# A change to a kernel

A Trainium2 kernel in Tile. Each change is traced through the code before it is run; then its result is given, and at the end why.

## The inputs

From the reference program:

~~~python
D_MODEL = 1024
BATCH = 1
SEQ = 256
DEPTH = 2
HEAD_DIM = 64
A_HEADS = 8
IDX_HEADS = 4
IDX_DIM = 64
TOPK_MAX = 256
B_HEADS = 4
B_VDIM = 2 * HEAD_DIM
D_A = A_HEADS * HEAD_DIM
D_B = B_HEADS * B_VDIM
FFN_HIDDEN = -(-8 * D_MODEL // (3 * 256)) * 256
ROPE_THETA = 10000.0
EPS = 1e-6
DENSE_Q_BLOCK = 128
SPARSE_Q_BLOCK = 32
POS_OFFSET_MAX = 4096
IN_WIDTHS = (D_A, D_A, D_A,
             IDX_HEADS * IDX_DIM, IDX_DIM, IDX_HEADS,
             B_HEADS * 2 * HEAD_DIM, B_HEADS * 2 * HEAD_DIM, D_B,
             2 * D_MODEL)
D_IN = sum(IN_WIDTHS)
kernel_name = "hybrid_dsa_diffattn_gated_swiglu"
_drawn_inputs = setup_inputs
def setup_inputs(seed: int = 0) -> dict:
    key = jax.random.key(seed)
    ks = jax.random.split(key, 20)
    f32 = jnp.float32
    def dense(k, shape, fan_in):
        return jax.random.normal(k, shape, f32) * (fan_in ** -0.5)
    def gain(k, shape):
        return 1.0 + 0.02 * jax.random.normal(k, shape, f32)
    x = jax.random.normal(ks[0], (BATCH, SEQ, D_MODEL), f32)
    offset = jax.random.randint(ks[1], (BATCH, 1), 0, POS_OFFSET_MAX, dtype=jnp.int32)
    positions = (offset + jnp.arange(SEQ, dtype=jnp.int32)[None, :]).astype(jnp.int32)
    return {
        "x": x,
        "positions": positions,
        "attn_norm": gain(ks[2], (DEPTH, D_MODEL)),
        "w_in": dense(ks[3], (DEPTH, D_MODEL, D_IN), D_MODEL),
        "gate_bias": 0.1 * jax.random.normal(ks[4], (DEPTH, 2 * D_MODEL), f32),
        "a_q_norm": gain(ks[5], (DEPTH, HEAD_DIM)),
        "a_k_norm": gain(ks[6], (DEPTH, HEAD_DIM)),
        "idx_k_norm": gain(ks[7], (DEPTH, IDX_DIM)),
        "b_q_norm": gain(ks[8], (DEPTH, HEAD_DIM)),
        "b_k_norm": gain(ks[9], (DEPTH, HEAD_DIM)),
        "diff_lambda": 0.1 * jax.random.normal(ks[10], (DEPTH, 4, HEAD_DIM), f32),
        "b_subln": gain(ks[11], (DEPTH, B_VDIM)),
        "w_up_a": dense(ks[12], (DEPTH, D_A, D_MODEL), D_A),
        "w_up_b": dense(ks[13], (DEPTH, D_B, D_MODEL), D_B),
        "w_out": dense(ks[14], (DEPTH, D_MODEL, D_MODEL), D_MODEL),
        "ffn_norm": gain(ks[15], (DEPTH, D_MODEL)),
        "w_ffn_in": dense(ks[16], (DEPTH, D_MODEL, 2 * FFN_HIDDEN), D_MODEL),
        "w_ffn_out": dense(ks[17], (DEPTH, FFN_HIDDEN, D_MODEL), FFN_HIDDEN),
    }
def setup_inputs(seed=0):
    import zlib
    import numpy as np
    out = dict(_drawn_inputs(seed))
    spreads = {}
    factors = {'a_q_norm': 8.0,
     'a_k_norm': 8.0,
     'idx_k_norm': 3.534,
     'b_q_norm': 3.821,
     'b_k_norm': 3.76,
     'b_subln': 3.839}
    for name, (base, spread) in spreads.items():
        noise = np.random.default_rng([zlib.crc32(name.encode()), seed]).standard_normal(out[name].shape)
        drawn = base * np.exp(spread * noise) if base else spread * noise
        out[name] = __import__('jax').numpy.asarray(drawn.astype(out[name].dtype))
    for name, factor in factors.items():
        out[name] = (out[name] * factor).astype(out[name].dtype)
    return out
~~~

## The kernel

This version passes the check below.

~~~python
import math
from contextlib import ExitStack
import numpy as np
import concourse.bass as bass
import concourse.tile as tile
from concourse import mybir
from concourse._compat import with_exitstack
F32 = mybir.dt.float32
F32R = mybir.dt.float32r
I32 = mybir.dt.int32
AF = mybir.ActivationFunctionType
ALU = mybir.AluOpType
AX = mybir.AxisListType
PSUM = bass.MemoryType.PSUM
P = 128
S = 256
D = 1024
DEPTH = 2
NT = S // P
FF = 2816
NFO = FF // 256
TAIL = 3
EPS = 1e-6
TOPK = S // 4
NEG = -1.0e30
MARK = -3.0e38
CUT = -1.0e37
A_Q, A_K, A_V = 0, 512, 1024
IDX = 1536
IDXW = 256 + 64 + 4
B_Q, B_K, B_V = IDX + IDXW, IDX + IDXW + 512, IDX + IDXW + 1024
GATE = IDX + IDXW + 1536
LAM_INIT = [0.8 - 0.6 * math.exp(-0.3 * l) for l in range(DEPTH)]
KIND = {"aq": 0, "ak": 1, "ik": 2, "bq": 3, "bk": 4}
DIST = 0
RING = 4
RAWS = 8
PARTS = 1
T2K = 17
BEHIND = -150
STEPS_A = (3, 5, 6, 9, 10, 12)
STEPS_B = (2, 3, 4, 6, 7, 8)
A_AT, B_AT = (1, 7), (1, 3)
QK_T, IX_T, SC_AT = 4, 4, 1
WARM = 4
MT_AT, FI_AT = 3, 3
WO = ((0, 0, 0), (0, 1, 0), (0, 0, 1), (1, 0, 0), (1, 1, 0), (0, 1, 1), (1, 0, 1), (1, 1, 1))
BLOCKS = ("ak", "gA0", "aq", "av", "bk", "gA1", "bq", "bv", "gB0", "uA", "gB1", "uB")
def unit_order():
    o = [("ix", 0), ("ix", 1)]
    def blk(n):
        o.extend([(n, 0), (n, 1)])
    for n in BLOCKS:
        blk(n)
    o.extend([("wo", i) for i in range(4)])
    for s in range(NFO):
        blk(f"fi{s}")
        if 0 < s <= NFO - TAIL:
            o.append(("fo", s - 1))
    o.extend([("fo", s) for s in range(NFO - TAIL, NFO)])
    return o
ORDER = unit_order()
PACKED = [u for u in ORDER if u[0] != "ix"]
@with_exitstack
def tile_trunk(ctx, tc, x, positions, wpk, widx, gnorm, gbias, gqk, dlam, subln, const, invf, out):
    nc = tc.nc
    cp = ctx.enter_context(tc.tile_pool(name="cp", bufs=1))
    wp = ctx.enter_context(tc.tile_pool(name="wp", bufs=1))
    pp = ctx.enter_context(tc.tile_pool(name="pp", bufs=1))
    tp = ctx.enter_context(tc.tile_pool(name="tp", bufs=2))
    sp = ctx.enter_context(tc.tile_pool(name="sp", bufs=6))
    ps = ctx.enter_context(tc.tile_pool(name="ps", bufs=4, space=PSUM))
    def small(w, name, tag=None, bufs=6):
        return sp.tile([P, w], F32, name=name, tag=tag or f"s{w}", bufs=bufs)
    def t2k(shape, name, dt=F32):
        return tp.tile(shape, dt, name=name, tag="t2k", bufs=T2K)
    def b8(shape, name, dt=F32):
        return pp.tile(shape, dt, name=name, tag="b8", bufs=5)
    def bank(name):
        return ps.tile([P, 512], F32, name=name, tag="ps", bufs=8)
    seq, uidx = [], {}
    for l in range(DEPTH):
        n = 0
        for nm in ORDER:
            uidx[(l,) + nm] = len(seq)
            if nm[0] == "ix":
                seq.append((widx[l, nm[1]], 4 * IDXW))
            else:
                seq.append((wpk[l, n], 2048))
                n += 1
    ready, split = [], [0]
    def split_half(prio=0):
        i, j = divmod(split[0], 2)
        split[0] += 1
        src, w = seq[i]
        c = slice(j * (w // 2), (j + 1) * (w // 2))
        with tc.high_priority(offset=prio):
            if j == 0:
                ready.append([wp.tile([P, 2048], F32R, name=f"w{h}{i}", tag="w" + h, bufs=RING) for h in "hl"])
            hi, lo = ready[i]
            raw = wp.tile([P, 1024], F32, name=f"raw{i}{j}", tag="raw", bufs=RAWS)[:, :w // 2]
            nc.sync.dma_start(raw, src[:, c])
            n = w // 2 // PARTS
            for k in range(PARTS):
                c = slice(j * (w // 2) + k * n, j * (w // 2) + (k + 1) * n)
                piece = raw[:, k * n:(k + 1) * n]
                nc.scalar.activation(hi[:, c], piece, AF.Copy)
                nc.vector.tensor_tensor(lo[:, c], piece, hi[:, c].bitcast(F32), ALU.subtract)
    def ensure(k):
        while split[0] < 2 * min(k + 1, len(seq)):
            split_half(BEHIND)
    def unit(l, name, i, kc, w):
        u = uidx[(l, name, i)]
        ensure(u + DIST)
        return [a[:, :kc * w].rearrange("p (a b) -> p a b", a=kc) for a in ready[u]]
    clock = {"q": 0, "n": 0}
    pend = []
    def later(d, fn):
        clock["n"] += 1
        pend.append((clock["q"] + d, clock["n"], fn))
    def tick():
        clock["q"] += 1
        while True:
            due = sorted([p for p in pend if p[0] <= clock["q"]], key=lambda p: p[:2])
            if not due:
                return
            pend.remove(due[0])
            due[0][2]()
    def thread(steps, start):
        for i, s in steps:
            later(start + i, s)
    def drain():
        while pend:
            tick()
    def mm3(acc, stat, mov, first, last):
        (sh, sl), (mh, ml) = stat, mov
        nc.tensor.matmul(acc, lhsT=sh, rhs=mh, start=first, stop=False)
        nc.tensor.matmul(acc, lhsT=sh, rhs=ml, start=False, stop=False)
        nc.tensor.matmul(acc, lhsT=sl, rhs=mh, start=False, stop=last)
    def tok(xT, kc, t):
        return [a[:, kc, t * P:(t + 1) * P] for a in xT]
    def transposes(b, src, chunks):
        for j, c in enumerate(chunks):
            nc.tensor.transpose(b[:, j * P:(j + 1) * P], src[:, c * P:(c + 1) * P], ident)
    xs = [cp.tile([P, D], F32, name=f"x{t}") for t in range(NT)]
    for c in range(2):
        nc.sync.dma_start(xs[0][:, 512 * c:512 * c + 512], x[0, :P, 512 * c:512 * c + 512])
    cst = cp.tile([P, 3 * P], F32, name="cst")
    ident, cb = cst[:, :P], cst[:, P:3 * P]
    mhalf = cp.tile([P, 8], F32, name="mhalf")
    nc.gpsimd.memset(mhalf, -0.5)
    def row(src, r, c, name):
        a = t2k([P, 512], name)
        nc.sync.dma_start(a, src[r:r + 1, 512 * c:512 * c + 512].to_broadcast([P, 512]))
        return a
    def gain_row(r, name):
        return [row(gnorm, r, c, f"{name}{c}") for c in range(2)]
    junk = cp.tile([P, 512], F32, name="junk")
    def rsqrt(dst, src, n):
        w = dst.shape[-1]
        nc.gpsimd.tensor_scalar(dst, src, 1.0 / n, EPS, ALU.mult, ALU.add)
        nc.gpsimd.tensor_tensor(dst, dst, mhalf[:, :w], ALU.pow)
    def hilo(dh, dl_, src):
        nc.scalar.activation(dh, src, AF.Copy)
        nc.vector.tensor_tensor(dl_, src, dh.bitcast(F32), ALU.subtract)
    def heads(v, n):
        return v.rearrange("p (h d) -> p h d", h=n)
    def halves(v):
        return v.rearrange("p h (two d) -> p h two d", two=2)
    def new_norm(name, g):
        return {"h": {}, "g": g, "name": name, "ss": {},
                "T": (b8([P, 8, S], name + "Th", F32R), b8([P, 8, S], name + "Tl", F32R))}
    def norm_half(N, t, c):
        if t not in N["ss"]:
            N["ss"][t] = small(2, f"{N['name']}ss{t}")
        cs = slice(512 * c, 512 * c + 512)
        nc.scalar.activation(junk, xs[t][:, cs], AF.Square, accum_out=N["ss"][t][:, c:c + 1])
    def norm_sum(N, t):
        N["r", t] = r = small(1, f"{N['name']}r{t}")
        ss = N["ss"][t]
        nc.gpsimd.tensor_tensor(r, ss[:, 0:1], ss[:, 1:2], ALU.add)
        rsqrt(r, r, D)
    def norm_scale(N, t):
        r = N["r", t]
        for c in range(2):
            cs = slice(512 * c, 512 * c + 512)
            N["h"][t, c] = t2k([P, 512], f"{N['name']}h{t}{c}")
            nc.vector.scalar_tensor_tensor(N["h"][t, c], xs[t][:, cs], r, N["g"][c], ALU.mult, ALU.mult)
    def norm_T(N, t):
        for g in range(2):
            b = bank(f"{N['name']}T{t}{g}")
            transposes(b, N["h"][t, g], range(4))
            hilo(*[a[:, 4 * g:4 * g + 4, t * P:(t + 1) * P] for a in N["T"]], heads(b, 4))
    def consts_in(l):
        gq = t2k([P, 512], f"gq{l}")[:, :320].rearrange("p (a b) -> p a b", a=5)
        nc.sync.dma_start(gq, gqk[l:l + 1, :].to_broadcast([P, 320]).rearrange("p (a b) -> p a b", a=5))
        sb = cp.tile([P, 1], F32, name=f"sb{l}")
        nc.sync.dma_start(sb, subln[l:l + 1, :].rearrange("o p -> p o"))
        dl = t2k([P, 512], f"dl{l}")
        nc.sync.dma_start(dl[:, :256], dlam[l:l + 1, :].to_broadcast([P, 256]))
        return gq, dl, sb
    with tc.manual_schedule(engines={mybir.EngineType.DVE, mybir.EngineType.Activation}):
        idle = t2k([P, 512], "idle")
        nc.vector.memset(idle, 0.0)
        warm = bank("warm")
        for _ in range(WARM):
            nc.tensor.matmul(warm, lhsT=idle[:, :P], rhs=idle, start=True, stop=True)
        posi = cp.tile([P, NT], I32, name="posi")
        nc.scalar.dma_start(posi, positions.rearrange("o (t p) -> p (o t)", p=P))
        ivf = cp.tile([P, 32], F32, name="ivf")
        nc.scalar.dma_start(ivf, invf.to_broadcast([P, 32]))
        nc.gpsimd.dma_start(ident, const[:, :P])
        nc.gpsimd.dma_start(cb, const[:, P:])
        NA = new_norm("a0", gain_row(0, "ga0"))
        for c in range(2):
            norm_half(NA, 0, c)
        norm_sum(NA, 0)
        C1 = 6.28125
        C2 = 0.00193023681640625
        C3 = 2.0 * math.pi - C1 - C2
        MAGIC = 12582912.0
        posf = cp.tile([P, NT], F32, name="posf")
        nc.vector.tensor_copy(posf, posi)
        rr = t2k([P, 512], "angle")
        ang, k, r = rr[:, :128], rr[:, 128:256], rr[:, 256:384]
        for t in range(NT):
            nc.vector.tensor_scalar(ang[:, 64 * t:64 * t + 32], ivf, posf[:, t:t + 1], None, ALU.mult)
            nc.vector.tensor_copy(ang[:, 64 * t + 32:64 * t + 64], ang[:, 64 * t:64 * t + 32])
        kv = k.rearrange("p (t two d) -> p two t d", t=NT, two=2)
        av = ang.rearrange("p (t two d) -> p two t d", t=NT, two=2)
        for j, turn in ((0, 0.25), (1, 0.0)):
            nc.vector.tensor_scalar(kv[:, j], av[:, j], 1.0 / (2.0 * math.pi), turn, ALU.mult, ALU.add)
        nc.vector.tensor_scalar(k, k, MAGIC, None, ALU.add)
        nc.vector.tensor_scalar(k, k, MAGIC, None, ALU.subtract)
        nc.vector.scalar_tensor_tensor(r, k, -C1, ang, ALU.mult, ALU.add)
        nc.vector.scalar_tensor_tensor(r, k, -C2, r, ALU.mult, ALU.add)
        nc.vector.scalar_tensor_tensor(r, k, -C3, r, ALU.mult, ALU.add)
        rv = r.rearrange("p (t two d) -> p two t d", t=NT, two=2)
        nc.vector.tensor_scalar(rv[:, 0], rv[:, 0], math.pi / 2, None, ALU.add)
        nc.vector.tensor_scalar(r, r, 3.1415925, -3.1415925, ALU.min, ALU.max)
        pl = cp.tile([P, NT, 2, 64], F32, name="plain")
        nc.scalar.activation(pl[:, :, :, 32:], r.rearrange("p (t two d) -> p t two d", t=NT, two=2), AF.Sin)
        nc.gpsimd.tensor_copy(pl[:, :, 0, :32], pl[:, :, 0, 32:])
        nc.gpsimd.tensor_scalar(pl[:, :, 1, :32], pl[:, :, 1, 32:], -1.0, None, ALU.mult)
        plain = [pl[:, t] for t in range(NT)]
        norm_scale(NA, 0)
        split_half()
        norm_T(NA, 0)
        split_half()
        for c in range(2):
            nc.sync.dma_start(xs[1][:, 512 * c:512 * c + 512], x[0, P:, 512 * c:512 * c + 512])
        split_half()
        for c in range(2):
            norm_half(NA, 1, c)
        norm_sum(NA, 1)
        split_half()
        C0 = consts_in(0)
        norm_scale(NA, 1)
    def layer_consts(l, gq, dl, sb):
        nc.gpsimd.tensor_scalar(sb, sb, 1.0 - LAM_INIT[l], None, ALU.mult)
        tabs = []
        for t in range(NT):
            cg = pp.tile([P, 5, 64], F32, name=f"cg{l}{t}", tag=f"cg{t}")
            sg = pp.tile([P, 5, 64], F32, name=f"sg{l}{t}", tag=f"sg{t}")
            nc.gpsimd.tensor_tensor(cg, gq, plain[t][:, 0:1, :].to_broadcast([P, 5, 64]), ALU.mult)
            gv = gq.rearrange("p a (two d) -> p a two d", two=2)
            for half in range(2):
                nc.gpsimd.tensor_tensor(
                    sg[:, :, 32 * half:32 * half + 32], gv[:, :, 1 - half, :],
                    plain[t][:, 1:2, 32 * half:32 * half + 32].to_broadcast([P, 5, 32]), ALU.mult)
            tabs.append((cg, sg))
        dv = dl[:, :256].rearrange("p (a two d) -> p a two d", a=2, two=2)
        pr = heads(dl[:, 256:384], 2)
        nc.vector.tensor_tensor(pr, dv[:, :, 0, :], dv[:, :, 1, :], ALU.mult)
        e2 = cp.tile([P, 2], F32, name=f"e2{l}")
        nc.vector.tensor_reduce(e2, pr, AX.X, ALU.add)
        nlam = cp.tile([P, 1], F32, name=f"nlam{l}")
        def lam():
            tc.keep_in_program_order(nc.scalar.activation(e2, e2, AF.Exp))
            nc.vector.tensor_tensor(nlam, e2[:, 1:2], e2[:, 0:1], ALU.subtract)
            nc.vector.tensor_scalar(nlam, nlam, -LAM_INIT[l], None, ALU.add)
        return tabs, sb, nlam, lam
    lays = [layer_consts(0, *C0), None]
    def rope(dst, src, cg, sg, n, name):
        b = t2k([P, 512], name + "b")[:, :n * 64]
        nc.vector.tensor_tensor(dst, src, cg[:, None, :].to_broadcast([P, n, 64]), ALU.mult)
        nc.vector.tensor_tensor(halves(heads(b, n)), halves(src)[:, :, ::-1, :],
                                halves(sg[:, None, :].to_broadcast([P, n, 64])), ALU.mult)
        nc.vector.tensor_tensor(dst, dst, heads(b, n), ALU.add)
    def qk_finish(acc, l, t, kind, dst, rq=None):
        name = f"{kind}{l}{t}"
        cg, sg = lays[l][0][t]
        i = KIND[kind]
        r = small(8, name + "r") if rq is None else rq
        for h in range(8):
            nc.scalar.activation(junk[:, 64 * h:64 * h + 64], acc[:, 64 * h:64 * h + 64], AF.Square,
                                 accum_out=r[:, h:h + 1])
        rsqrt(r, r, 64)
        if rq is None:
            src = t2k([P, 512], name + "xn")
            nc.vector.tensor_tensor(heads(src, 8), heads(acc, 8), r[:, :, None].to_broadcast([P, 8, 64]), ALU.mult)
        else:
            src = acc
            nc.vector.tensor_scalar(r, r, 0.125, None, ALU.mult)
        q = t2k([P, 512], name + "q")
        rope(heads(q, 8), heads(src, 8), cg[:, i, :], sg[:, i, :], 8, name)
        def fin():
            b = bank(name + "T")
            transposes(b, q, range(4))
            nc.scalar.activation(dst(), heads(b, 4), AF.Copy)
        later(QK_T, fin)
    def idx_finish(acc, l, t, I):
        name = f"ix{l}{t}"
        cg, sg = lays[l][0][t]
        iw = I["iw"][t]
        nc.vector.tensor_scalar(iw, acc[:, 320:324], 0.5, None, ALU.mult)
        r = small(1, name + "r")
        nc.scalar.activation(junk[:, :64], acc[:, 256:320], AF.Square, accum_out=r)
        rsqrt(r, r, 64)
        q = t2k([P, 512], name + "q")
        rope(heads(q[:, :256], 4), heads(acc[:, :256], 4), plain[t][:, 0, :], plain[t][:, 1, :], 4, name)
        kn = q[:, 384:448]
        nc.vector.tensor_scalar(kn, acc[:, 256:320], r, None, ALU.mult)
        rope(heads(q[:, 256:320], 1), heads(kn, 1), cg[:, 2, :], sg[:, 2, :], 1, name + "k")
        nc.vector.tensor_copy(q[:, 320:384], q[:, 256:320])
        def fin():
            b = bank(name + "T")
            transposes(b, q, range(3))
            nc.scalar.activation(I["iqT"][t], heads(b[:, :256], 2), AF.Copy)
            nc.scalar.activation(I["ikT"][:, t * P:(t + 1) * P], b[:, 256:384], AF.Copy)
            later(SC_AT, lambda: indexer(l, t, I))
        later(IX_T, fin)
    def indexer(l, t, I):
        K = (t + 1) * P
        o = S - K
        name = f"sc{l}{t}"
        iqT, ikT, iw, nb = I["iqT"][t], I["ikT"], I["iw"][t], I["nb"][t]
        w = nb[:, :K]
        d = [bank(f"{name}d{j}") for j in range(2)]
        for pr in range(2):
            for j in range(2):
                nc.tensor.matmul(d[j][:, pr * S:pr * S + K], lhsT=iqT[64 * j:64 * j + 64, pr, :],
                                 rhs=ikT[64 * j:64 * j + 64, :K], start=True, stop=True)
        for j in range(2):
            rd = t2k([P, 512], f"{name}r{j}")
            dv = heads(d[j], 2)[:, :, :K]
            rv = heads(rd, 2)[:, :, :K]
            nc.scalar.activation(rv, dv, AF.Relu, scale=0.125)
            for pr in range(2):
                prev = cb[:, o:o + K] if pr == 0 and j == 0 else w
                nc.vector.scalar_tensor_tensor(w, rv[:, pr, :], iw[:, 2 * pr + j:2 * pr + j + 1], prev,
                                               ALU.mult, ALU.add)
        for _ in range(TOPK // 8):
            m8 = small(8, name + "m8", "m8", 2)
            nc.vector.max(m8, w)
            nc.vector.match_replace(w, m8, w, MARK)
        nc.vector.tensor_scalar(w, w, CUT, NEG, ALU.is_gt, ALU.mult)
        if t == 0:
            nc.vector.tensor_tensor(w, w, cb[:, o:o + K], ALU.min)
    def qk(st, name, qT, kT, c, K):
        st["d"] = [bank(f"{name}l{j}") for j in range(2)]
        for i in range(2):
            for j in range(2):
                nc.tensor.matmul(st["d"][j][:, i * S:i * S + K], lhsT=qT[64 * j:64 * j + 64, c + i, :],
                                 rhs=kT[64 * j:64 * j + 64, c + i, :K], start=True, stop=True)
    def exps(st, name, c, K, bias, s, rq):
        i = c % 2
        m = t2k([P, 512], name + "m")
        mx = small(2, name + "x", "mx")
        for j in range(2):
            nc.vector.tensor_tensor_reduce(m[:, j * S:j * S + K], st["d"][j][:, i * S:i * S + K], bias, 1.0, MARK,
                                           ALU.add, ALU.max, accum_out=mx[:, j:j + 1])
        r = rq[:, 2 * c:2 * c + 2]
        nc.vector.scalar_tensor_tensor(mx, mx, -1.0, r, ALU.mult, ALU.mult)
        for j in range(2):
            nc.scalar.activation(m[:, j * S:j * S + K], m[:, j * S:j * S + K], AF.Exp, bias=mx[:, j:j + 1],
                                 scale=r[:, j:j + 1], accum_out=s[:, j:j + 1])
        return m
    def pair_steps(STEPS, st, first, exp_fn, T_fn, pv_fn, fin):
        return [
            (0, lambda: (first(), st["qk"](0), exp_fn(0), exp_fn(1))),
            (STEPS[0], lambda: T_fn(0)),
            (STEPS[1], lambda: (T_fn(1), pv_fn(0))),
            (STEPS[2], lambda: (st["qk"](2), exp_fn(2), exp_fn(3), pv_fn(1))),
            (STEPS[3], lambda: T_fn(2)),
            (STEPS[4], lambda: (T_fn(3), pv_fn(2))),
            (STEPS[5], lambda: (pv_fn(3), fin())),
        ]
    def attn_a(l, t, q, kT, v, nb, yT, rq):
        K = (t + 1) * P
        n = t + 1
        st = {"e": {}, "eT": {}}
        def first():
            st["pv"] = bank(f"Apv{l}{t}")
            st["s"] = small(8, f"As{l}{t}", "As", 2)
        st["qk"] = lambda c: qk(st, f"A{l}{t}{c}", q[t], kT, c, K)
        def exp_fn(c):
            st["e"][c] = exps(st, f"A{l}{t}{c}", c, K, nb[:, :K], st["s"][:, 2 * c:2 * c + 2], rq)
        def T_fn(c):
            b = bank(f"A{l}{t}{c}T")
            e = st["e"].pop(c)
            for j in range(2):
                for k in range(n):
                    nc.tensor.transpose(b[:, (n * j + k) * P:(n * j + k + 1) * P],
                                        e[:, j * S + k * P:j * S + k * P + P], ident)
            eT = t2k([P, 512], f"A{l}{t}{c}eT")
            nc.scalar.activation(eT[:, :2 * K], b[:, :2 * K], AF.Copy)
            st["eT"][c] = eT
        def pv_fn(c):
            eT = st["eT"].pop(c)
            for j in range(2):
                h = 2 * c + j
                for k in range(n):
                    nc.tensor.matmul(st["pv"][:, 64 * h:64 * h + 64],
                                     lhsT=eT[:, (n * j + k) * P:(n * j + k + 1) * P],
                                     rhs=v[:, k, 64 * h:64 * h + 64], start=(k == 0), stop=(k == n - 1))
        def fin():
            r = small(8, f"Ar{l}{t}")
            nc.vector.reciprocal(r, st["s"])
            y = t2k([P, 512], f"Ay{l}{t}")
            nc.vector.tensor_tensor(heads(y, 8), heads(st["pv"], 8), r[:, :, None].to_broadcast([P, 8, 64]), ALU.mult)
            def yt():
                b = bank(f"AyT{l}{t}")
                transposes(b, y, range(4))
                hilo(*[a[:, :, t * P:(t + 1) * P] for a in yT], heads(b, 4))
            later(2, yt)
        return pair_steps(STEPS_A, st, first, exp_fn, T_fn, pv_fn, fin)
    def attn_b(l, t, q, kT, v, yT, rq):
        K = (t + 1) * P
        n = t + 1
        o = S - K
        st = {"e": {}, "eT": {}}
        _, sb, nlam, _ = lays[l]
        def first():
            st["pv"] = bank(f"Bpv{l}{t}")
            st["s"] = small(8, f"Bs{l}{t}", "As", 2)
            st["r"] = small(8, f"Br{l}{t}", "Br", 2)
        st["qk"] = lambda c: qk(st, f"B{l}{t}{c}", q[t], kT, c, K)
        def exp_fn(h):
            name = f"B{l}{t}{h}"
            s = st["s"][:, 2 * h:2 * h + 2]
            r = st["r"][:, 2 * h:2 * h + 2]
            e = exps(st, name, h, K, cb[:, o:o + K], s, rq)
            nc.vector.reciprocal(r, s)
            cf = small(1, name + "c", "cf")
            nc.vector.scalar_tensor_tensor(cf, r[:, 1:2], nlam, s[:, 0:1], ALU.mult, ALU.mult)
            nc.vector.scalar_tensor_tensor(e[:, :K], e[:, S:S + K], cf, e[:, :K], ALU.mult, ALU.add)
            st["e"][h] = e
        def T_fn(h):
            b = bank(f"B{l}{t}{h}T")
            transposes(b, st["e"].pop(h), range(n))
            eT = t2k([P, 512], f"B{l}{t}{h}eT")
            nc.scalar.activation(eT[:, :K], b[:, :K], AF.Copy)
            st["eT"][h] = eT
        def pv_fn(h):
            eT = st["eT"].pop(h)
            for k in range(n):
                nc.tensor.matmul(st["pv"][:, P * h:P * h + P], lhsT=eT[:, k * P:(k + 1) * P],
                                 rhs=v[:, k, P * h:P * h + P], start=(k == 0), stop=(k == n - 1))
        def fin():
            name = f"Bf{l}{t}"
            ss = small(4, name + "ss")
            for h in range(4):
                nc.scalar.activation(junk[:, P * h:P * h + P], st["pv"][:, P * h:P * h + P], AF.Square,
                                     accum_out=ss[:, h:h + 1])
            r1 = st["r"].rearrange("p (h c) -> p h c", c=2)[:, :, 0]
            w = small(4, name + "w")
            nc.vector.tensor_tensor(w, ss, r1, ALU.mult)
            nc.vector.tensor_tensor(w, w, r1, ALU.mult)
            rsqrt(w, w, P)
            nc.vector.tensor_tensor(w, w, r1, ALU.mult)
            y = t2k([P, 512], name + "y")
            nc.vector.tensor_tensor(heads(y, 4), heads(st["pv"], 4), w[:, :, None].to_broadcast([P, 4, P]), ALU.mult)
            def yt():
                b = bank(name + "T")
                transposes(b, y, range(4))
                yh, yl = [a[:, :, t * P:(t + 1) * P] for a in yT]
                nc.scalar.activation(yh, heads(b, 4), AF.Copy, scale=sb)
                nc.vector.scalar_tensor_tensor(yl, heads(b, 4), sb, yh.bitcast(F32), ALU.mult, ALU.subtract)
            later(3, yt)
        return pair_steps(STEPS_B, st, first, exp_fn, T_fn, pv_fn, fin)
    def by_tok(acc, xT, t, W, k0, nk, first, last):
        for kc in range(nk):
            mm3(acc, tok(xT, k0 + kc, t), [a[:, kc, :] for a in W], first and kc == 0, last and kc == nk - 1)
    def tok_block(l, name, xT, t, evac, ncol=512, mid=None):
        acc = bank(f"{name}{l}{t}")
        for half in range(2):
            by_tok(acc[:, :ncol], xT, t, unit(l, name, half, 4, ncol), 4 * half, 4, half == 0, half == 1)
            if half == 1:
                evac(acc)
            if ncol == 512 or half == 1:
                tick()
            if half == 0 and mid:
                mid()
    def gates(l, g, c, xT, dst):
        gb = row(gbias, l, 2 * (g == "gB") + c, f"{g}{l}{c}b")
        for t in range(NT):
            tok_block(l, f"{g}{c}", xT, t, lambda acc: nc.vector.tensor_tensor(
                dst[:, t, 512 * c:512 * c + 512], acc, gb, ALU.add))
    def ups(l, g, yT, evac):
        for t in range(NT):
            for c in range(2):
                acc = bank(f"{g}{l}{c}{t}")
                by_tok(acc, yT, t, unit(l, g, c, 4, 512), 0, 4, True, True)
                evac(c, t, acc)
                tick()
    for l in range(DEPTH):
        xT = NA["T"]
        I = {"iqT": [pp.tile([P, 2, P], F32, name=f"iqT{l}{t}", tag=f"iqT{t}") for t in range(NT)],
             "ikT": pp.tile([P, S], F32, name=f"ikT{l}", tag="ikT"),
             "iw": [cp.tile([P, 4], F32, name=f"iw{l}{t}") for t in range(NT)],
             "nb": [pp.tile([P, S], F32, name=f"nb{l}{t}", tag=f"nb{t}") for t in range(NT)]}
        KV = [b8([P, 2, 1024], f"KV{i}{l}") for i in range(2)]
        K8 = [a[:, 0].rearrange("p (c k) -> p c k", c=4) for a in KV]
        V8 = [a[:, 1].rearrange("p (t d) -> p t d", t=NT) for a in KV]
        Q = {"aq": {}, "bq": {}}
        def q_dst(kind, t):
            def f():
                Q[kind][t] = t2k([P, 4, P], f"{kind}T{l}{t}")
                return Q[kind][t]
            return f
        def k_dst(i, t):
            return lambda: K8[i][:, :, t * P:(t + 1) * P]
        def k_fin(kind, i, t):
            return lambda acc: qk_finish(acc, l, t, kind, k_dst(i, t))
        RQ = {(kind, t): cp.tile([P, 8], F32, name=f"rq{kind}{l}{t}") for kind in ("aq", "bq") for t in range(NT)}
        def q_fin(kind, t):
            return lambda acc: qk_finish(acc, l, t, kind, q_dst(kind, t), RQ[kind, t])
        def v_fin(i, t):
            return lambda acc: nc.scalar.activation(V8[i][:, t, :], acc, AF.Copy)
        gA, gB, yA, yB, mT = [], [], [], [], []
        cols = [slice(512 * c, 512 * c + 512) for c in range(2)]
        def y_tiles(n):
            return [pp.tile([P, 4, S], F32R, name=f"{n}{h}{l}", tag="yT", bufs=2) for h in "hl"]
        def up_a(c, t, acc):
            nc.vector.tensor_tensor(gA[0][:, t, cols[c]], acc, gA[0][:, t, cols[c]], ALU.mult)
        def up_b(c, t, acc):
            m = t2k([P, 512], f"m{l}{c}{t}")
            nc.vector.tensor_tensor(m, acc, gB[0][:, t, cols[c]], ALU.mult)
            nc.vector.tensor_tensor(m, m, gA[0][:, t, cols[c]], ALU.add)
            def fin():
                b = bank(f"mT{l}{c}{t}")
                transposes(b, m, range(4))
                hilo(*[a[:, 4 * c:4 * c + 4, t * P:(t + 1) * P] for a in mT], heads(b, 4))
            later(MT_AT, fin)
        for name in BLOCKS:
            if name[0] == "g":
                G, c = (gA if name[1] == "A" else gB), int(name[2])
                if c == 0:
                    G.append(b8([P, NT, D], f"{name}{l}"))
                gates(l, name[:2], c, xT, G[0])
                if c == 1:
                    nc.scalar.activation(G[0], G[0], AF.Sigmoid)
            elif name == "uA":
                ups(l, "uA", yA, up_a)
                yB += y_tiles("yB")
            elif name == "uB":
                mT += [b8([P, 8, S], f"mT{h}{l}", F32R) for h in "hl"]
                ups(l, "uB", yB, up_b)
            else:
                for t in range(NT):
                    if name == "ak":
                        tok_block(l, "ix", xT, t, lambda acc: idx_finish(acc, l, t, I), IDXW)
                    fin = {"ak": lambda: k_fin("ak", 0, t), "bk": lambda: k_fin("bk", 1, t),
                           "aq": lambda: q_fin("aq", t), "bq": lambda: q_fin("bq", t),
                           "av": lambda: v_fin(0, t), "bv": lambda: v_fin(1, t)}[name]()
                    tok_block(l, name, xT, t, fin, mid=(lambda: norm_T(NA, 1)) if name == "ak" and t == 0 else None)
                    if name == "av" and t == 0:
                        yA += y_tiles("yA")
                        for i in range(NT):
                            thread(attn_a(l, i, Q["aq"], K8[0], V8[0], I["nb"][i], yA, RQ["aq", i]), A_AT[i])
                    if name == "bv" and t == 0:
                        lays[l][3]()
                        for i in range(NT):
                            thread(attn_b(l, i, Q["bq"], K8[1], V8[1], yB, RQ["bq", i]), B_AT[i])
        NF = new_norm(f"f{l}", gain_row(DEPTH + l, f"gf{l}"))
        wacc = {}
        for n, (c, k, t) in enumerate(WO):
            if n == 7:
                norm_T(NF, 0)
            if k == 0:
                wacc[c, t] = bank(f"wo{l}{c}{t}")
            by_tok(wacc[c, t], mT, t, unit(l, "wo", 2 * c + k, 4, 512), 4 * k, 4, k == 0, k == 1)
            if k == 1:
                cs = slice(512 * c, 512 * c + 512)
                nc.vector.tensor_tensor(xs[t][:, cs], xs[t][:, cs], wacc[c, t], ALU.add)
                norm_half(NF, t, c)
                if c == 1:
                    norm_sum(NF, t)
                    norm_scale(NF, t)
            tick()
        fT = NF["T"]
        aT = {}
        if l + 1 < DEPTH:
            lays[l + 1] = layer_consts(l + 1, *consts_in(l + 1))
        facc = {}
        def fi_fin(s, t, acc):
            g = t2k([P, 512], f"sg{l}{s}{t}")
            nc.scalar.activation(g[:, :S], acc[:, :S], AF.Silu)
            nc.vector.tensor_tensor(g[:, S:], g[:, :S], acc[:, S:], ALU.mult)
            def fin():
                b = bank(f"aTT{l}{s}{t}")
                transposes(b, g, range(2, 4))
                a = t2k([P, 2, 2, P], f"aT{l}{s}{t}", F32R)
                hilo(a[:, 0], a[:, 1], heads(b[:, :S], 2))
                aT[s, t] = a
            later(FI_AT, fin)
        def fo_part(s, t, c):
            W = unit(l, "fo", s, 2, D)
            if (t, c) not in facc:
                facc[t, c] = bank(f"fo{l}{t}{c}")
            for kc in range(2):
                mm3(facc[t, c], [aT[s, t][:, j, kc] for j in range(2)],
                    [w[:, kc, 512 * c:512 * c + 512] for w in W], s == 0 and kc == 0, s == NFO - 1 and kc == 1)
        def slab(s, t, mid=None):
            tok_block(l, f"fi{s}", fT, t, lambda acc: fi_fin(s, t, acc), mid=mid)
        slab(0, 0)
        slab(1, 0, mid=lambda: norm_T(NF, 1))
        for s in range(NFO):
            for t in range(NT):
                if s > 1 or t:
                    slab(s, t)
            if 0 < s <= NFO - TAIL:
                for t in range(NT):
                    for c in range(2):
                        fo_part(s - 1, t, c)
                    tick()
        if l + 1 < DEPTH:
            NA = new_norm(f"a{l + 1}", gain_row(l + 1, f"ga{l + 1}"))
        for t in range(NT):
            for c in range(2):
                for s in range(NFO - TAIL, NFO):
                    if t == 1 and c == 1 and s == NFO - 2 and l + 1 < DEPTH:
                        norm_T(NA, 0)
                    fo_part(s, t, c)
                cs = slice(512 * c, 512 * c + 512)
                nc.vector.tensor_tensor(xs[t][:, cs], xs[t][:, cs], facc[t, c], ALU.add)
                if l + 1 < DEPTH:
                    norm_half(NA, t, c)
                else:
                    nc.sync.dma_start(out[0, t * P:(t + 1) * P, cs], xs[t][:, cs])
                tick()
            if l + 1 < DEPTH:
                norm_sum(NA, t)
                norm_scale(NA, t)
def pack(w_in, w_up_a, w_up_b, w_out, w_ffn_in, w_ffn_out):
    wpk = np.empty((DEPTH, len(PACKED), P, 2048), np.float32)
    widx = np.empty((DEPTH, 2, P, 4 * IDXW), np.float32)
    col = {"ak": A_K, "aq": A_Q, "av": A_V, "bk": B_K, "bq": B_Q, "bv": B_V,
           "gA0": GATE, "gA1": GATE + 512, "gB0": GATE + 1024, "gB1": GATE + 1536}
    def lay(w):
        return w.reshape(w.shape[0] // P, P, w.shape[1]).transpose(1, 0, 2).reshape(P, -1)
    for l in range(DEPTH):
        for h in range(2):
            widx[l, h] = lay(w_in[l, 512 * h:512 * h + 512, IDX:IDX + IDXW])
        for n, (name, i) in enumerate(PACKED):
            if name in col:
                w = w_in[l, 512 * i:512 * i + 512, col[name]:col[name] + 512]
            elif name in ("uA", "uB"):
                w = (w_up_a if name == "uA" else w_up_b)[l, :, 512 * i:512 * i + 512]
            elif name == "wo":
                c, k = divmod(i, 2)
                w = w_out[l, 512 * k:512 * k + 512, 512 * c:512 * c + 512]
            elif name.startswith("fi"):
                c = 256 * int(name[2:])
                w = w_ffn_in[l, 512 * i:512 * i + 512]
                w = np.concatenate([w[:, c:c + 256], w[:, FF + c:FF + c + 256]], axis=1)
            else:
                w = w_ffn_out[l, 256 * i:256 * i + 256, :]
            wpk[l, n] = lay(w)
    return wpk, widx
def kernel(x, positions, attn_norm, w_in, gate_bias, a_q_norm, a_k_norm, idx_k_norm, b_q_norm, b_k_norm,
           diff_lambda, b_subln, w_up_a, w_up_b, w_out, ffn_norm, w_ffn_in, w_ffn_out):
    import concourse.bacc as bacc
    from concourse.bass_utils import run_bass_kernel_spmd
    f = np.asarray
    wpk, widx = pack(f(w_in), f(w_up_a), f(w_up_b), f(w_out), f(w_ffn_in), f(w_ffn_out))
    i = np.arange(P)
    tri = i[None, :] > i[:, None]
    const = np.zeros((P, 3 * P), np.float32)
    const[:, :P] = np.eye(P)
    const[:, 2 * P:3 * P][tri] = NEG
    invf = (np.float32(1) / (10000.0 ** (np.arange(0, 64, 2) / 64)).astype(np.float32)).astype(np.float32)[None]
    arrays = {
        "x": f(x), "positions": f(positions), "wpk": wpk, "widx": widx,
        "gnorm": np.concatenate([f(attn_norm), f(ffn_norm)], axis=0),
        "gbias": f(gate_bias),
        "gqk": np.concatenate([f(a) for a in (a_q_norm, a_k_norm, idx_k_norm, b_q_norm, b_k_norm)], axis=1),
        "dlam": f(diff_lambda).reshape(DEPTH, 256),
        "subln": f(b_subln), "const": const, "invf": invf,
    }
    arrays = {k: np.ascontiguousarray(v) for k, v in arrays.items()}
    nc = bacc.Bacc("TRN2", target_bir_lowering=False, num_devices=1)
    aps = {k: nc.dram_tensor(k, v.shape, mybir.dt.from_np(v.dtype), kind="ExternalInput").ap()
           for k, v in arrays.items()}
    out = nc.dram_tensor("out", (1, S, D), F32, kind="ExternalOutput").ap()
    with tile.TileContext(nc) as tc:
        with tc.manual_schedule(engines={mybir.EngineType.PE, mybir.EngineType.Pool}):
            tile_trunk(tc, out=out, **aps)
    r = run_bass_kernel_spmd(nc, [arrays], core_ids=[0])
    return r.results[0]["out"]
~~~

## The check

Each version is built for the chip and then run in the instruction-level simulator with its race detector on. The run must end, and the outputs must be finite and agree with the reference within bounds. A version can fail by a data race, a semaphore race, a deadlock, NaN or inf, wrong values, a read of memory that it has not written, or a refusal by the build. The simulator fills memory that was never written with NaN and refuses most reads of bytes that still belong to an earlier tile. Tile gives a tile its slot at its first write; tiles of one tag take their slots in the order in which the code first writes them, while other ready work may be reordered; a deadlock over slots is found when the kernel is built.

## Change 1, to the kernel above

~~~diff
--- before.py
+++ after.py
@@ -34,11 +34,11 @@
 KIND = {"aq": 0, "ak": 1, "ik": 2, "bq": 3, "bk": 4}
 DIST = 0
 RING = 4
-RAWS = 8
+RAWS = 5
 PARTS = 1
 T2K = 17
 BEHIND = -150
-STEPS_A = (3, 5, 6, 9, 10, 12)
+STEPS_A = (3, 5, 8, 11, 13, 16)
 STEPS_B = (2, 3, 4, 6, 7, 8)
 A_AT, B_AT = (1, 7), (1, 3)
 QK_T, IX_T, SC_AT = 4, 4, 1
~~~

### Trace

1. The diff has two hunks' worth of constants.
   - `RAWS` 8 → 5: slots of tag `raw` in `wp`, the staging tile of `split_half`.
   - `STEPS_A` (3, 5, 6, 9, 10, 12) → (3, 5, 8, 11, 13, 16): ticks at which `attn_a` issues its transposes, products and `fin`. This touches `Apv` banks, `As`, `t2k` and the tag `yT` tiles `yA`.

2. `RAWS`. Each half writes `raw` by `nc.sync.dma_start(raw, src[:, c])`. It is read by the `hi` activation and the `lo` subtract, then freed. Does anything hold more than five? With `DIST = 0`, `ensure(u)` splits unit u just before its matmuls. From half 5 on, each half takes a slot that an earlier half has freed. Each half's readers need only a `w` slot, freed by matmuls of a unit four earlier. No later half is needed to free an earlier one, so fewer slots only cost time.

3. Tick count. The threads start after `tok_block` of `av`, t = 0; call that clock 0. A 512-wide `tok_block` ticks twice. So `av` t = 1 ends at 2, `bk` at 6, `gA1` at 10, `bq` at 14, `bv` t = 0 at 16 (B threads start), `bv` t = 1 at 18 and `gB0` at 22. Then comes `uA`.

4. A threads, with `A_AT = (1, 7)`.
   - t = 0: steps at 1, 4, 6, 9, 12, 14, 17.
   - t = 1: steps at 7, 10, 12, 15, 18, 20, 23.
   - `fin` ends in `later(2, yt)`, so `yt` lands at 19 and 25. With the old steps these were 15 and 21, both before 22.

5. Tag `As` has two slots. Are there three tiles live? A0's `s` is last read at 17 by its `fin`. Sorting by `(due, n)` puts that ahead of B0's `first` at 17. B1's `first` is at 19, while A1's `s` is read at 23 and B0's at 21. That makes three tiles for two slots, so B1's exps wait. Can A1's `s` be freed without B1? Its last reader is `nc.vector.reciprocal(r, st["s"])`, which needs the exps from tick 15 and an `s8` slot. It needs nothing from the PE after tick 15, and DVE is not in the manual schedule there. It may run early, so a cycle is not shown, although the margin is gone.

6. PSUM. Around tick 19 the held banks are `Apv` t = 1, `Bpv` t = 0 and `Bpv` t = 1, plus one `acc`, two `d` banks and transient transposes. This stays within eight in code order. `t2k` near 19: A1's `eT` and one `m`, two `bqT`, two B0 tiles, two B1 tiles, one bias row and `Ay0`, about ten of 17.

7. Does `uA` find `yA` written? `ups` runs t outer, c inner, with one tick after each:
   - clock 22: t = 0, c = 0 reads `yA[:, :, 0:128]`, written at 19. Tick 23 runs A1's `fin`.
   - clock 23: t = 0, c = 1. Tick 24 runs no `yt`.
   - clock 24: t = 1, c = 0. `tok(xT, kc, t)` gives `a[:, kc, 128:256]` of both `yA` tiles.
   - tick 25: `yt` for t = 1 finally runs `hilo(*[a[:, :, t * P:(t + 1) * P] for a in yT], heads(b, 4))`.

   The matmuls of t = 1, c = 0 are therefore issued one tick before the only instructions that write those columns.

8. Could a dependency repair that? The writer comes later in the program. Program-order tracking makes it a write after a read, so `yt` waits for the matmuls. PE is also in the manual schedule, so its matmuls stay ahead of that transpose. No other line writes columns 128:256 of `yA`. In layer 0 these are the first tiles of tag `yT`, so the bytes have never been written. The last trip, t = 1, c = 1 at clock 25, reads valid data.

9. B threads: `fin` at 25 and 27, `yt` at 28 and 30. `uA` ends at 26 and `gB1` at 30, so `uB` starts with both written. These times do not change.

10. Weighing: step 7 is certain on every schedule, in layer 0. The tight `As` slots are only a possible stall. Forecast: the run meets matmul operands never written; NaN spreading from them would be the consequence.

Verdict before the run: it reads memory that it has not written, or goes out of bounds (chance of passing: 3 in 100).

### Result

The version read memory that it had not written, or went out of bounds.

~~~text
RuntimeError: Attempt to read data for sbuf tensor yAh0_752 (id: 134) accessed memory that's uninitialized
~~~

## Trying a fix

Step 7 found this: `yAh0` in the message is the high tile of `yA` in layer 0, and its columns 128:256 are written one tick late. The repair must bring A1's `yt` to tick 24; lowering only the last entry of `STEPS_A` keeps the other spacing.

~~~diff
--- before.py
+++ after.py
@@ -39,5 +39,5 @@
 T2K = 17
 BEHIND = -150
-STEPS_A = (3, 5, 8, 11, 13, 16)
+STEPS_A = (3, 5, 8, 11, 13, 15)
 STEPS_B = (2, 3, 4, 6, 7, 8)
 A_AT, B_AT = (1, 7), (1, 3)
~~~

A1's `fin` moves to tick 22 and its `yt` to 24, which runs before the matmuls of t = 1, c = 0; both layers keep the same count. A0 ends at 16, with `yt` at 18. B1 still opens at 19 while A1's `s` and B0's `s` are live, but A1's reciprocal needs no later PE work and now comes earlier. `RAWS` and the bank totals are unchanged. The remaining risk is a slot cycle from the new order. Chance of passing: 90 in 100.

The patched version passed the check.

The run confirms that `yt` at 24 is early enough; the patched version was not run on a chip. The patch cures the fault. It gives up one tick of the change's wider spacing, between the last two entries, for both A threads. Starting A1 one tick sooner, with `A_AT = (1, 6)`, would also bring its `yt` to 24, untested. `RAWS = 5` passed only together with the other constants.

## Why change 1 failed

Dependencies follow program order: a read issued before its writer has nothing to wait for, and the later write can only wait for the read. This comes from the order in which the deferred steps are issued. Before the change, the last step of 12 put the write three ticks ahead of its reader.

A chip would be harmed (not run): those matmuls would take whatever bytes lie there, and `up_a` would carry them into `gA`.

The trace in hindsight. Step 7 decided it, and its ticks 22 to 25 recount correctly. Step 8 closed the escape through a dependency.

Step 1's "two hunks' worth" is false: the diff prints one hunk with two changed lines. Step 6 is also wrong in counting both `Bpv` banks as held around tick 19: a slot is given at the first write, and `pv_fn(0)` first writes them at 20 and 22, which only lowers the count at 19.

The patched version keeps `RAWS = 5` and passes, as step 2 expected. It also settles, for its own order, step 5's open question of a cycle over `As`: B1's `first` is still at 19, while A1's `s` is read at 22 and B0's last at 21. Three tiles still compete for two slots, and no deadlock follows. The failing version had already been built and had reached the simulator's read, so no slot deadlock was found there either.

To carry over. When step offsets of a deferred thread grow, add every start, last step and nested `later` delay, and compare that tick with the tick at which each consumer of its output is issued, separately for each token tile.
